# A change to a kernel

A Trainium2 kernel in raw Bass. Each change is traced through the code before it is run; then its result is given, and at the end why.

## The inputs

From the reference program:

~~~python
D_MODEL = 1024
BATCH = 1
SEQ = 256
DEPTH = 1
DEC_BATCH = 8
DEC_SEQ = 1
PAST_LEN = 2048
PAGE_SIZE = 128
D_RNN = D_MODEL
RNN_HEADS = 16
RNN_BLOCK = D_RNN // RNN_HEADS
CONV_W = 4
RG_C = 8.0
SSD_EXPAND = 2
D_INNER = SSD_EXPAND * D_MODEL
SSD_HEAD_DIM = 64
SSD_HEADS = D_INNER // SSD_HEAD_DIM
SSD_GROUPS = 4
HEADS_PER_GROUP = SSD_HEADS // SSD_GROUPS
D_STATE = 128
SSD_CONV_DIM = D_INNER + 2 * SSD_GROUPS * D_STATE
CHUNK = 128
N_EXPERTS = 32
TOP_K = 4
D_EXPERT = D_MODEL
SWIGLU_LIMIT = 7.0
SWIGLU_ALPHA = 1.702
EXPERT_BLOCK = 128
EPS = 1e-6
IN_SPLITS = (D_RNN,
             2 * D_RNN,
             2 * D_RNN + D_INNER,
             2 * D_RNN + D_INNER + SSD_CONV_DIM,
             2 * D_RNN + D_INNER + SSD_CONV_DIM + SSD_HEADS,
             2 * D_RNN + D_INNER + SSD_CONV_DIM + SSD_HEADS + D_MODEL)
N_IN = IN_SPLITS[-1] + D_MODEL
kernel_name = 'hybrid_rglru_ssd_moe_step'
~~~

The reference program's inputs, by name, type and shape:

~~~text
x_prompt: float32 [1, 256, 1024]
x_sample: float32 [8, 1, 1024]
state_lru_conv: float32 [1, 8, 3, 1024]
state_lru_h: float32 [1, 8, 1024]
state_ssd_conv: float32 [1, 8, 3, 3072]
state_ssd: float32 [1, 8, 32, 64, 128]
norm_mix: float32 [1, 1024]
w_in: float32 [1, 1024, 9248]
conv_lru_w: float32 [1, 4, 1024]
conv_lru_b: float32 [1, 1024]
w_rg: float32 [1, 16, 64, 64]
b_rg: float32 [1, 16, 64]
w_ig: float32 [1, 16, 64, 64]
b_ig: float32 [1, 16, 64]
lam: float32 [1, 1024]
w_proj_a: float32 [1, 1024, 1024]
conv_ssd_w: float32 [1, 4, 3072]
conv_ssd_b: float32 [1, 3072]
dt_bias: float32 [1, 32]
a_log: float32 [1, 32]
d_skip: float32 [1, 32]
ssd_norm: float32 [1, 2048]
w_proj_b: float32 [1, 2048, 1024]
w_out: float32 [1, 1024, 1024]
norm_ffn: float32 [1, 1024]
w_router: float32 [1, 1024, 32]
b_router: float32 [1, 32]
w_gate_up: float32 [1, 32, 1024, 2048]
b_gate_up: float32 [1, 32, 2048]
w_down: float32 [1, 32, 1024, 1024]
b_down: float32 [1, 32, 1024]
norm_final: float32 [1024]
~~~

## The kernel

This version passes the check below. Parts that the changes do not touch are left out, as marked.

~~~python
from contextlib import ExitStack
import concourse.bass as bass
from concourse import mybir
from concourse.alu_op_type import AluOpType as ALU
ACT = mybir.ActivationFunctionType
F32 = mybir.dt.float32
U32 = mybir.dt.uint32
I32 = mybir.dt.int32
AXX = mybir.AxisListType.X
P = 128
D = 1024
KT = D // P
# ... lines 13 to 20 left out
HEADS, HD, GROUPS, NS = 32, 64, 4, 128
HPG = HEADS // GROUPS
E, TOPK, SLOTS = 32, 4, 64
# ... lines 24 to 27 left out
NCONV = 32
GATE, Z, GA, GB, NPLAIN = 0, 8, 24, 32, 40
# ... lines 30 to 32 left out
FILLED = sum(map(len, FILL))
SLOT = 2048
NSLOT = 12
WIDE = 2 * SLOT
MSLOT = 8
ROUND = 2
QUADS = E // 4
QUAD = 4 * SLOTS
PAIR = 2 * SLOTS
PAIRS = E // 2
CHUNKS = 12
WARM = 14
def build(nc, a):
    with ExitStack() as ctx:
# ... lines 47 to 50 left out
        ring = sb("ring", [P, NSLOT * SLOT])
        pc_t = sb("plain_conv", [P, (NPLAIN + NCONV) * NT])
        plain_t, conv_t = pc_t[:, 0:NPLAIN * NT], pc_t[:, NPLAIN * NT:(NPLAIN + NCONV) * NT]
        xT_t = sb("xT", [P, KT * NT])
        exn_t = sb("exn", [P, SLOT + KT * NT])
        ex_t, xnT_t = exn_t[:, 0:SLOT], exn_t[:, SLOT:SLOT + KT * NT]
        ident = sb("ident", [P, P])
        ones = sb("ones", [P, P])
        before = sb("before", [P, P])
# ... lines 60 to 67 left out
        plain = plain_t[:, :].rearrange("p (t n) -> p t n", n=NT)
# ... lines 69 to 71 left out
        stream = [ring[:, s * SLOT:(s + 1) * SLOT] for s in range(NSLOT)]
        wide = [ring[:, s * WIDE:(s + 1) * WIDE] for s in range(6)]
        wide += [exn_t[:, 0:WIDE], pc_t[:, NPLAIN * NT - SLOT:NPLAIN * NT + SLOT]]
        A0 = 4 * SLOT
# ... lines 76 to 79 left out
        x_sq = [arena(T0, D), arena(T0 + D, D), arena(T0 + 2 * D, D)]
        x_diag = arena(T0 + 3 * D, 3 * P).rearrange("p (t n) -> p t n", n=P)
        rows_c = arena(T0 + 3 * D + 3 * P, P)
        ssq0, rms0 = small[:, 136:139], small[:, 140:143]
        lru = [arena(T0 + i * KT * NT, KT * NT).rearrange("p (t n) -> p t n", n=NT) for i in range(3)]
        x_rows = plain_t[:, 0:3 * D].rearrange("p (t d) -> p t d", d=D)
        hist_rows = plain_t[:, 3 * D:7 * D]
        rows_a = plain_t[:, 7 * D:7 * D + P]
        rows_b = plain_t[:, 7 * D + P:7 * D + 2 * P]
        h0_rows = plain_t[:, 7 * D + 2 * P:8 * D + 2 * P]
        gw = plain_t[:, GB * NT:GB * NT + 16 * P].rearrange("p (g t c) -> p g t c", g=2, t=KT)
        b_rg, b_ig, lam = vec[:, 0:8], vec[:, 8:16], vec[:, 16:24]
        ssd_norm, n_ffn, n_mix, dskip = vec[:, 24:40], vec[:, 40:48], vec[:, 48:56], vec[:, 56:72]
        sp4, sp8n = vec[:, 72:80], vec[:, 80:88]
        lt = [small[:, 8 * i:8 * i + 8] for i in range(5)]
        h0T = small[:, 64:128].rearrange("p (t b) -> p t b", b=TS)
        dsk = small[:, 128:130]
        dt_b, a_log, a_neg = hv[:, 0:1], hv[:, 1:2], hv[:, 2:3]
        xd = arena(0, 2 * 2048).rearrange("p (c h q) -> p c h q", c=2, h=HEADS)
        b_tok = arena(4096, 1024).rearrange("p (c g n) -> p c g n", c=2, g=GROUPS)
        s0T = arena(5120, 2048)
        fin_st = arena(7168, 1024).rearrange("p (r t n) -> p r t n", r=2, t=4)
        m_dec = [arena(o, 1024).rearrange("p (h q) -> p h q", h=HPG) for o in (8192, T0 + 5248)]
        yT = arena(T0, 16 * NT).rearrange("p (t n) -> p t n", n=NT)
        c_dec = [arena(o, 1024).rearrange("p (h q) -> p h q", h=HPG) for o in (T0 + 4224, 4096)]
        xw = [arena(o, 1536).rearrange("p (w h q) -> p w h q", w=3, h=HPG) for o in (T0 + 5248, T0)]
        cb = plain_t[:, GA * NT:GA * NT + 1024].rearrange("p (c g q) -> p c g q", c=2, g=GROUPS)
        hist_out = plain_t[:, Z * NT:Z * NT + 4096]
        h_out_t = plain_t[:, GB * NT:GB * NT + 1024]
        tok = small[:, 384:512].rearrange("p (w h) -> p w h", w=4)
        last = small[:, 512:576].rearrange("p (c h) -> p c h", c=2)
        wdec = small[:, 576:672].rearrange("p (w h) -> p w h", w=3)
        tmp_s = small[:, 192:384]
        dtw = [lru[i // 4][0:HEADS, i % 4 * 2, :] for i in range(8)]
        rstd = rstd_t[:, :].rearrange("p (w n) -> p w n", n=NT)
        dtT, acT, daT = rstd[0:HEADS, 1, :], rstd[0:HEADS, 2, :], rstd[0:HEADS, 3, :]
        diag = hv[:, 0:64]
        st = [v.rearrange("p (l n) -> p l n", n=NS)
              for v in (conv_t[:, LX * NT:LX * NT + 2048], arena(0, 2048), arena(2048, 2048), arena(T0 + 4224, 2048))]
        early_st = arena(5120, 2048).rearrange("p (l n) -> p l n", n=NS)
        def outer_of(i):
            return outer[0 if i < 2 else i % 2]
        outer = [v.rearrange("p (l n) -> p l n", n=NS) for v in (ex_t[:, :], arena(4096, 2048))]
        bc_rows = plain_t[:, GA * NT + 1024:GA * NT + 2048]
        bc = [v.rearrange("p (b w n) -> p b w n", b=4, w=2) for v in (conv_t[:, BT * NT:BT * NT + 1024], arena(7168, 1024))]
        dt_s, da_s = rstd[:, 0, 0:TS], rstd[:, 0, TS:2 * TS]
        y_s = rstd[:, 0, 16:144].rearrange("p (l b) -> p l b", b=TS)
        x_s = small[:, 256:384].rearrange("p (l b) -> p l b", b=TS)
        xds = small[:, 256:384].rearrange("p (t b) -> p t b", b=TS)
        ys = small[:, 0:128].rearrange("p (t b) -> p t b", b=TS)
# ... lines 130 to 136 stand in the diff
        n_final = conv_t[:, 5 * D + PAIR + E + 2:6 * D + PAIR + E + 2]
        squares = ring[:, 0:3 * D].rearrange("p (t d) -> p t d", t=3)
        at = [6 * D + PAIR + E + 2]
        def scratch(*shape):
            size = 1
            for n in shape:
                size *= n
            v = conv_t[:, at[0]:at[0] + size]
            at[0] += size
            assert at[0] <= NCONV * NT
            if len(shape) == 1:
                return v
            names = "abc"[:len(shape)]
            return v.rearrange(f"p ({' '.join(names)}) -> p {' '.join(names)}", **dict(zip(names, shape)))
        logits, mark = scratch(3, E), scratch(3, E)
        slot_of = scratch(3, E + 2)
        top, top_i, top_f = scratch(3, 8), scratch(3, 8).bitcast(U32), scratch(3, TOPK)
        hot = scratch(3, TOPK, E)
        tmp_e, tmp_g, gates = scratch(E), scratch(3, E), scratch(3, E)
        gates_e = scratch(3, E)
        steps_f, rstd_u, gate_sum, ssq_p = scratch(MAXP), scratch(3), scratch(3), scratch(3)
        pg = rstd_t[:, 0:3 * P].rearrange("p (t w s) -> p t w s", t=3, w=2)
        pgt = rstd_t[:, 3 * P:3 * P + NT]
        pick_e = conv_t[:, 5 * D:5 * D + PAIR].rearrange("p (w s) -> p w s", w=2)
# ... lines 161 to 170 stand in the diff
        eps_col = small[:, 728:729]
        row_of = arena(6144, GROUPS * P).rearrange("p (g c) -> p g c", g=GROUPS)[0:GROUPS]
        y_rms = rstd[0:GROUPS, 0, :]
        ROWS = (P, P, TS)
        ac_dram = nc.dram_tensor("ac_dram", [HEADS, TP], F32, kind="Internal").ap()
        x_dram = nc.dram_tensor("x_dram", [HEADS * HD, TS], F32, kind="Internal").ap()
        y_dram = nc.dram_tensor("y_dram", [HEADS * HD, TS], F32, kind="Internal").ap()
        bc_dram = nc.dram_tensor("bc_dram", [TS, 2 * GROUPS * NS], F32, kind="Internal").ap()
        ps = [ctx.enter_context(nc.psum_tensor(f"bank{i}", [P, 512], F32)) for i in range(8)]
        uses = [(f"x{k}", "s") for k in range(4)] + [("vec", "v")] + [(f"x{k}", "s") for k in (4, 5)] + [("rs0", "v")]
        uses += [(f"x{k}", "s") for k in (6, 7)]
        uses += [("hist0", "v"), ("hist1", "v"), ("h0", "v"), ("dt", "v"), ("tok", "v")]
        uses += [(f"ho{q}", "s") for q in range(8)]
        uses += [(f"xs{c}{g}", "v") for c in range(2) for g in range(GROUPS)]
        uses += [(f"bt{c}", "s") for c in range(2)] + [(f"cb{c}", "s") for c in range(2)]
        uses += [("smp", "v"), ("bc0", "s"), ("bc1", "s")]
        uses += [(f"{r}{t}", "s") for t in range(KT) for r in ("rg", "ig")] + [(f"hl{q}", "s") for q in range(2)]
        for g in range(GROUPS):
            uses += [(f"s0{g}", "s"), (f"fs{g}", "s")]
        uses += [(f"y{c}{g}", "v") for c in range(2) for g in range(GROUPS)]
        uses += [("gn", "s")] + [(f"gb{g}", "v") for g in range(GROUPS)]
        index = {name: n for n, (name, _) in enumerate(uses)}
        assert len(index) == len(uses)
        nth = {name: sum(w == who for _, w in uses[:index[name]]) for name, who in uses}
        def bank(name):
            return ps[2 + index[name] % 6]
        filled, emptied = sem("psum_filled"), {"v": sem("psum_emptied_by_dve"), "s": sem("psum_emptied_by_act")}
        def open_bank(name):
            if index[name] >= 6:
                prev, who = uses[index[name] - 6]
                nc.tensor.wait_ge(emptied[who], nth[prev] + 1)
            return bank(name)
        def take_bank(eng, name):
            eng.wait_ge(filled, index[name] + 1)
# ... lines 205 to 211 stand in the diff
            pick_e_ready pick_ready sum_half rms_ready router_loaded sg_ready silu_done smp_ready sq_sum sqrt_done
            sq0_ready ssq0_set st_done u_ready u_filled u_taken usq_ready part_ready urms_ready rstd_ready ug_ready vec_loaded vec_set w_used wdec_exp wdec_in wr_scaled logits_filled rank0_filled rank0_taken rank12_filled total_filled
            pick0_ready nffx_loaded
            x_var x_diag xs_back xs_out xn_ready xt_filled xt_ready xw_ready y_copied y_final y_step y_stored ys_back ys_out
            ysq_ready ysum_ready ypair_ready columns_set rows_set yr_ready yz_ready z_silu""".split()
        S = {name: sem(name) for name in names}
        st_loaded, st_stored = [sem(f"st_loaded{i}") for i in range(4)], [sem(f"st_stored{i}") for i in range(4)]
        place = [(2, 1), (0, 1), (1, 1), (0, 2), (2, 2), (3, 1), (1, 2), (0, 3)]
        m_spread, c_spread = [sem(f"m_spread{i}") for i in range(2)], [sem(f"c_spread{i}") for i in range(2)]
        x_loaded = [sem(f"x_loaded{t}") for t in range(3)]
        bc_landed = [sem(f"bc_landed{i}") for i in range(2)]
# ... lines 223 to 229 stand in the diff
        p_rows = [ps[0:2], ps[2:4], ps[6:8]]
        p_gu = [ps[0:2], ps[2:4]]
        landed = [sem(f"stream_landed{i}") for i in range(4)]
        dve_step, pool_step = sem("dve_step"), sem("pool_step")
        def linker(eng, step):
            count = [0]
            def link(ins):
                count[0] += 1
                ins.then_inc(step, 1)
                eng.wait_ge(step, count[0])
            return link
        def mm(out, w, x, start, stop):
            return nc.tensor.matmul(out, w, x, start=start, stop=stop)
        block = ctx.enter_context(nc.Block())
        @block.sync
        def _(sp):
            sp.dma_start(x_rows[:, 0, :], a["x_prompt"][0, 0:P, :]).then_inc(x_loaded[0], 16)
            sp.dma_start(x_rows[0:TS, 2, :], a["x_sample"][:, 0, :]).then_inc(x_loaded[2], 16)
            for name, r, n in (("lam", 56, 8), ("ssd_norm", 64, 16)):
                sp.dma_start(rows_b[r:r + n, :], a[name].rearrange("o (t c) -> (o t) c", c=P)).then_inc(S["vec_loaded"], 16)
            for name, r in (("b_rg", 40), ("b_ig", 48)):
                sp.dma_start(rows_b[r:r + 8, :].rearrange("t (h j) -> t h j", h=2),
                              a[name][0].rearrange("(t h) j -> t h j", h=2)).then_inc(S["vec_loaded"], 16)
            sp.dma_start(dsk[0:16, :], a["d_skip"][0].rearrange("(t h) -> t h", h=2)).then_inc(S["dskip_loaded"], 16)
            w_in = a["w_in"][0].rearrange("(k p) c -> p k c", p=P)
            def load_small():
                sp.dma_start(dt_b, a["dt_bias"][0].rearrange("(h o) -> h o", o=1)).then_inc(S["heads_loaded"], 16)
                sp.dma_start(a_log, a["a_log"][0].rearrange("(h o) -> h o", o=1)).then_inc(S["heads_loaded"], 16)
                sp.dma_start(hist_rows[0:24, 0:3072], a["state_ssd_conv"][0].rearrange("b j c -> (b j) c")).then_inc(S["hist_loaded"], 16)
                sp.dma_start(hist_rows[0:24, 3072:4096], a["state_lru_conv"][0].rearrange("b j c -> (b j) c")).then_inc(S["hist_loaded"], 16)
                sp.dma_start(h0_rows[0:TS, :], a["state_lru_h"][0]).then_inc(S["hist_loaded"], 16)
                sp.dma_start(n_ffn_x.rearrange("p (k s) -> p k s", s=2),
                              a["norm_ffn"][0].rearrange("(k p s) -> p k s", p=P, s=2)).then_inc(S["nffx_loaded"], 16)
                sp.wait_ge(S["gates_zeroed"], 1)
                for w, name in enumerate(("w_rg", "w_ig")):
                    for h in range(2):
                        sp.dma_start(gw[64 * h:64 * h + 64, w, :, 64 * h:64 * h + 64],
                                      a[name][0].rearrange("(t h) i j -> h i t j", h=2)[h]).then_inc(S["gates_loaded"], 16)
                sp.dma_start(arena(T0 + 3 * KT * NT, KT * HEADS).rearrange("p (k c) -> p k c", k=KT),
                              a["w_in"][0].rearrange("(k p) c -> p k c", p=P)[:, :, DT_COL:DT_COL + HEADS]).then_inc(S["heads_loaded"], 16)
            free_at, tiles = [0] * 4, 0
            for col in W_COL:
                if col == W_COL[1]:
                    load_small()
                for s in range(4):
                    if free_at[s]:
                        sp.wait_ge(S["acc_ready"], free_at[s])
                    sp.dma_start(stream[s].rearrange("p (k c) -> p k c", k=KT),
                                 w_in[:, :, col + 256 * s:col + 256 * s + 256]).then_inc(landed[s], 16)
# ... lines 279 to 295 stand in the diff
                for c in range(D // width):
                    s = c % 4
                    sp.wait_ge(S["acc_ready"], free_at[s])
                    sp.dma_start(stream[s].rearrange("p (k c) -> p k c", k=k),
                                 wv[:, :, c * width:(c + 1) * width]).then_inc(landed[s], 16)
                    tiles += width // P
                    free_at[s] = tiles
                    if k == 2 * KT and c == 4:
                        sp.wait_ge(S["yz_ready"], GROUPS + 1)
# ... lines 305 to 339 stand in the diff
                for r in range(ROUND):
                    load_pair(ROUND * q + r, r, ROUND * q + r)
            for r in range(ROUND):
                load_pair(PAIRS - ROUND + r, r, PAIRS - ROUND + r, final=r == ROUND - 1)
            sp.wait_ge(S["passes_ready"], 1)
# ... lines 345 to 351 stand in the diff
                        load_pair(PAIRS * p + PAIRS - ROUND + r, r, PAIRS - ROUND + r, final=r == ROUND - 1)
            sp.wait_ge(S["out_ready"], 2)
            sp.dma_start(a["out_0"][0, 0:P, :], rows_out[:, 0, :]).then_inc(S["y_stored"], 16)
            sp.wait_ge(S["out_ready"], 4)
            sp.dma_start(a["out_0"][0, P:2 * P, :], rows_out[:, 1, :]).then_inc(S["y_stored"], 16)
            sp.wait_ge(S["out_ready"], 6)
            sp.dma_start(a["out_1"][:, 0, :], rows_out[0:TS, 2, :]).then_inc(S["y_stored"], 16)
            sp.wait_ge(S["y_stored"], 48)
        @block.gpsimd
        def _(pool):
            link = linker(pool, pool_step)
            nc.gpsimd.memset(ones[:, :], 1.0)
            link(nc.gpsimd.memset(ident[:, :], 0.0))
            nc.gpsimd.affine_select(out=ident[:, :], in_=ident[:, :], compare_op=ALU.not_equal, fill=1.0,
                                    base=0, pattern=[[-1, P]], channel_multiplier=1).then_inc(S["ident_set"], 1)
            nc.gpsimd.memset(gw, 0.0).then_inc(S["gates_zeroed"], 1)
            nc.gpsimd.memset(cmask[:, :], 0.0)
            link(nc.gpsimd.memset(before[:, :], 1.0))
            nc.gpsimd.affine_select(out=cmask[:, :], in_=cmask[:, :], compare_op=ALU.is_ge, fill=NEG,
                                    base=0, pattern=[[1, P]], channel_multiplier=-1)
            nc.gpsimd.affine_select(out=before[:, :], in_=before[:, :], compare_op=ALU.is_gt, fill=0.0,
                                    base=0, pattern=[[1, P]], channel_multiplier=-1)
            nc.gpsimd.iota(slot_no[:, :], pattern=[[1, (MAXP + 1) * SLOTS]], base=1, channel_multiplier=0,
                           allow_small_or_imprecise_dtypes=True)
            nc.gpsimd.iota(e_no[:, :], pattern=[[1, E]], base=0, channel_multiplier=0,
                           allow_small_or_imprecise_dtypes=True).then_inc(S["consts_set"], 1)
            def states(name, i):
                return a[name][0, i].rearrange("h (u l) n -> (h u) l n", u=P // HEADS)
            def state_of(i):
                return st[place[i][0]] if i else early_st
            def load_state(i):
                nc.gpsimd.dma_start(state_of(i), states("state_ssd", i)).then_inc(st_loaded[place[i][0]], 16)
            def store_state(i):
                pool.wait_ge(S["st_done"], i + 1)
                nc.gpsimd.dma_start(states("out_9", i), state_of(i)).then_inc(st_stored[place[i][0]], 16)
            def wait_stored(i):
                pool.wait_ge(st_stored[place[i][0]], 16 * place[i][1])
            def outer_product(i):
# ... lines 390 to 400 left out
            def load_bc(half):
                for g in range(GROUPS):
                    src = bc_dram[4 * half:4 * half + 4, :].rearrange("b (w g n) -> g b w n", w=2, g=GROUPS)[g]
                    nc.gpsimd.dma_start(bc[half][32 * g:32 * g + 32], src.unsqueeze(0).to_broadcast([32, 4, 2, NS])).then_inc(bc_landed[half], 16)
# ... lines 405 to 458 left out
        def _(act):
# ... lines 460 to 480 left out
            def take_tiles(first, end):
                for t in range(first, end):
# ... lines 483 to 497 left out
            act.wait_ge(S["dt_z"], 1)
            nc.scalar.activation(dtw[1], dtw[1], ACT.Exp, scale=-1.0).then_inc(S["dt_exp"], 1)
# ... lines 500 to 603 left out
            first = 48 + FILLED
            take_tiles(first, first + 2)
            outer_product(4)
            take_tiles(first + 2, first + 3)
            act.wait_ge(bc_landed[1], 64)
            outer_product(5)
            take_tiles(first + 3, first + 5)
            outer_product(6)
            take_tiles(first + 5, first + 7)
            outer_product(7)
            take_tiles(first + 7, first + 8)
            act.wait_ge(S["acc_emptied"], 56)
            nc.scalar.activation(plain[:, Z:Z + 16, :], plain[:, Z:Z + 16, :], ACT.Silu).then_inc(S["z_silu"], 1)
            take_tiles(first + 8, first + 9)
# ... lines 618 to 620 left out
            for g in range(GROUPS):
                square_gated((4 * g, 4 * g + 4), slice(0, TP), g + 1)
                if g % 2:
                    take_tiles(first + 9 + g // 2, first + 10 + g // 2)
            take_tiles(first + 11, 74)
            square_gated((0, 16), slice(TP, NT), GROUPS + 1)
# ... lines 627 to 634 left out
            act.dma_start(w_router, a["w_router"][0].rearrange("(k p) e -> p k e", p=P)).then_inc(S["router_loaded"], 16)
# ... lines 636 to 639 left out
            act.dma_start(y_out[0:E, :], a["b_down"][0]).then_inc(S["bias_loaded"], 16)
            def square_u(t, h):
                act.wait_ge(S["u_filled"], 3 * h + t + 1)
                nc.scalar.activation(u_junk[t][h][0:ROWS[t], :], p_u[t][h][0:ROWS[t], :], ACT.Square,
                                     accum_out=ssq_h[0:ROWS[t], t, h:h + 1]).then_inc(S["usq_ready"], 1)
            def root_u(t):
                act.wait_ge(S["part_ready"], t + 1)
                act.wait_ge(S["usq_ready"], 4 + t)
                nc.scalar.activation(ssq[0:ROWS[t], t:t + 1], ssq_h[0:ROWS[t], t, 1:2], ACT.Sqrt, bias=ssq_p[0:ROWS[t], t:t + 1],
                                     scale=1.0 / D).then_inc(S["urms_ready"], 1)
# ... lines 650 to 654 left out
            for h in range(2):
                for t, n in enumerate(ROWS):
                    act.wait_ge(S["rstd_ready"], t + 1)
                    nc.scalar.activation(u_tok[0:n, t, 512 * h:512 * h + 512], p_u[t][h][0:n, :], ACT.Copy,
# ... lines 659 to 682 left out
            nc.scalar.copy(y_out[:, 0:1], y_out[:, 0:1]).then_inc(S["y_copied"], 1)
            act.wait_ge(S["passes_ready"], 1)
            n_passes = act.value_load(passes[0:1, 0:1], min_val=1, max_val=MAXP)
            def take_pair(p, quad, u, r, final=False, first=False):
                i = PAIRS * p + 2 * quad + r
                g = QUADS * p + quad + 1
                if first:
# ... lines 690 to 699 left out
                if not (final and r):
                    if not final:
                        take_gathered(g, 1 - u, 2 * r)
                    take_hidden(2 * i + 1, 1)
                    if not final:
                        take_gathered(g, 1 - u, 2 * r + 1)
                    act.wait_ge(S["w_used"], CHUNKS * i + CHUNKS)
                    for h in range(2):
                        ins = nc.scalar.copy(y_out[:, 512 * h:512 * h + 512], p_y[h][:, :])
# ... lines 709 to 713 left out
                nc.scalar.copy(y_out[:, 0:512], p_y[0][:, :]).then_inc(S["y_half_copied"], 1)
            with act.Fori(0, n_passes) as p:
                with act.If(p > 0):
                    for b in range(2):
                        take_xt(QUADS * p, 0, b, p_first[b], True)
                take_pair(p, 0, 0, 0, first=True)
                take_pair(p, 0, 0, 1)
                with act.Fori(0, QUADS // 2 - 1) as q:
                    for u in range(2):
                        for r in range(ROUND):
                            take_pair(p, 2 * q + 1 + u, 1 - u, r)
                for r in range(ROUND):
                    take_pair(p, QUADS - 1, 1, r, True)
            def square_rows(t, h):
                n = ROWS[t]
                act.wait_ge(S["fin_filled"], 6 * n_passes + (3 * h + t))
                nc.scalar.activation(squares[0:n, t, 512 * h:512 * h + 512], p_rows[t][h][0:n, :],
                                     ACT.Square, accum_out=ssq_h[0:n, t, h:h + 1]).then_inc(S["sq_sum"], 1)
            def root_rows(t):
# ... lines 733 to 735 left out
                nc.scalar.activation(ssq[0:n, t:t + 1], ssq_h[0:n, t, 1:2], ACT.Sqrt, bias=ssq_p[0:n, t:t + 1],
                                     scale=1.0 / D).then_inc(S["fin_rms"], 1)
# ... lines 738 to 746 left out
        def _(pe):
            pe.wait_ge(S["ident_set"], 1)
            def turn(out, src, k):
                return nc.tensor.transpose(out, src, ident[0:k, 0:k])
# ... lines 751 to 775 left out
            def in_tile(g, t):
                slot, m = t // 2, t % 2
                if m == 0:
                    pe.wait_ge(landed[slot], 16 * g + 16)
                first = isinstance(g, int) and g == t == 0
                if not first:
                    pe.wait_ge(S["acc_emptied"], 8 * g + t - 1)
                for k in range(KT):
                    w = stream[slot][:, 256 * k + P * m:256 * k + P * m + P]
                    if first:
# ... lines 786 to 788 left out
            def in_groups(g0, n):
# ... lines 790 to 792 left out
                else:
                    with pe.Fori(g0, g0 + n) as g:
# ... lines 795 to 807 left out
            pe.wait_ge(S["dskip_spread"], 1)
# ... lines 809 to 819 left out
            for w, src in enumerate((dtT, dtT, acT, acT)):
                turn(b[:, HEADS * w:HEADS * w + HEADS], src[:, CHUNK * (w % 2):CHUNK * (w % 2) + CHUNK], HEADS)
# ... lines 822 to 840 left out
            for c in range(2):
                b = open_bank(f"cb{c}")
                for g in range(GROUPS):
                    w = slice(CHUNK * c, CHUNK * c + CHUNK)
                    ins = mm(b[:, P * g:P * g + P], conv[:, BT + g, w], conv[:, CT + g, w], True, True)
                ins.then_inc(filled, 1)
            pe.wait_ge(S["ex_set"], 1)
# ... lines 848 to 899 left out
            def project(g0, k_tiles, x_of, tiles0, first=0, end=8, ready=None):
                per = 16 // k_tiles
                for t in range(first, end):
# ... lines 903 to 910 left out
                    for k in range(k_tiles):
                        if t == 0 and ready:
                            pe.wait_ge(*ready(k))
                        width = SLOT // k_tiles
# ... lines 915 to 934 left out
            def logits_step(k):
                pe.wait_ge(S["acc2_emptied"], KT + k + 1)
                for t, n in enumerate(ROWS):
                    mm(p_logits[0:n, E * t:E * t + E], xT[:, k, P * t:P * t + n], w_router[:, k, :], False, False)
# ... lines 939 to 981 left out
            mm(p_total[:, 0:E], ones[:, :], mark[:, 0, :], True, False).then_inc(S["fin_filled"], 5)
            mm(p_total[:, 0:E], ones[:, :], mark[:, 1, :], False, False)
            mm(p_total[:, 0:E], ones[0:TS, :], mark[0:TS, 2, :], False, True).then_inc(S["total_filled"], 1)
            u_cols = u_tok.rearrange("p t (k i s) -> p t k s i", i=P, s=2)
            def gather_part(out, c, t):
                return mm(out, u_cols[0:ROWS[t], t, c // 2, c % 2, :], pick[0:ROWS[t], t].rearrange("p w s -> p (w s)"), t == 0, t == 2)
            def gather(out, c):
                for t in range(3):
                    ins = gather_part(out[:, QUAD * (c % 2):QUAD * (c % 2) + QUAD], c, t)
                if c % 2:
                    ins.then_inc(S["xt_filled"], 1)
            def first_part(c, t):
                ins = gather_part(p_first[c // 2][c % 2][:, 0:QUAD], c, t)
                if t == 2 and c % 2:
                    ins.then_inc(S["xt_filled"], 1)
            pe.wait_ge(S["u_taken"], 4)
            for t in range(3):
                pe.wait_ge(S["pick0_ready"], t + 1)
                for c in range(4):
                    first_part(c, t)
            pe.wait_ge(S["passes_ready"], 1)
            n_passes = pe.value_load(passes[0:1, 0:1], min_val=1, max_val=MAXP)
            pe.wait_ge(S["u_taken"], 6)
            def turn_hidden(m):
                pe.wait_ge(S["ha_ready"], m + 1)
                cols = ha.rearrange("p (i s) -> p s i", s=4)
                for c in range(4):
                    ins = turn(p_ht[:, P * c:P * c + P], cols[:, c, :], P)
                ins.then_inc(S["ht_filled"], 1)
            def combine(i, c):
                pe.wait_ge(S["comb_emptied"], KT * i + c + 1)
                mm(p_comb[c % 2][:, 0:NT], y_out[:, P * c:P * c + P], pgt, True, True).then_inc(S["comb_filled"], 1)
            def turn_rest(t):
                n = ROWS[t]
                for h in range(2):
                    for c in range(4):
                        mm(p_rows[t][h][0:n, P * c:P * c + P], xT[:, 4 * h + c, P * t:P * t + n], ident[:, :], c == 0, False)
            def add_last(t, h):
                n = ROWS[t]
                mm(p_rows[t][h][0:n, :], pgt[:, P * t:P * t + n], y_out[:, 512 * h:512 * h + 512], False, True).then_inc(S["fin_filled"], 1)
# ... lines 1022 to 1035 stand in the diff
                        mm(p_gu[x][n // 2][SLOTS * (n % 2):SLOTS * (n % 2) + SLOTS, :],
                           pick_e[E * n:E * n + E, x, :], e_bias[E * n:E * n + E, :], True, False)
                def gate_up(x, kk):
                    w = arrived(4 * x + kk)
                    for k in (2 * kk, 2 * kk + 1):
                        for n in range(4):
                            o = 2 * D * (k % 2) + 512 * n
                            ins = mm(p_gu[x][n // 2][SLOTS * (n % 2):SLOTS * (n % 2) + SLOTS, :],
                                     xt_at(u, k, QUAD)[:, PAIR * r + SLOTS * x:PAIR * r + SLOTS * x + SLOTS],
                                     w[:, o:o + 512], False, k == KT - 1)
                    ins.then_inc(S["w_used"], 1)
                def down(kk):
                    w = [arrived(KT + 2 * kk + x) for x in range(2)]
                    for c in range(4):
                        for h in range(2):
                            for x in range(2):
                                ins = down_part(w[x], x, kk, c, h)
                                if c == 3 and h:
                                    ins.then_inc(S["w_used"], 1)
                def down_part(w, x, kk, c, h):
                    return mm(p_y[h][SLOTS * x:SLOTS * x + SLOTS, :], ht[:, x, c, SLOTS * kk:SLOTS * kk + SLOTS],
                              w[:, D * c + 512 * h:D * c + 512 * h + 512], kk == c == 0, kk == 1 and c == 3)
                def down_last():
                    for x in range(2):
                        w = arrived(KT + 2 + x)
                        for c in range(4):
                            ins = down_part(w, x, 1, c, 0)
                    ins.then_inc(S["y_half"], 1)
# ... lines 1064 to 1070 stand in the diff
                            pe.wait_ge(S["y_half_copied"], p + 1)
                            add_last(0, 0)
                    add_last(1, 0)
                    pe.wait_ge(S["y_copied"], i + 2)
                    add_last(0, 1)
                    add_last(1, 1)
                    add_last(2, 0)
                    add_last(2, 1)
                filled_by_now = 4 * g + 4 + (0 if final else 2 * r)
                pe.wait_ge(S["pick_e_ready"], i + 1)
                if not first:
                    pe.wait_ge(S["xt_ready"], filled_by_now)
                bias(0)
                for kk in range(4):
                    if first:
                        pe.wait_ge(S["xt_ready"], 4 * g + kk + 1)
                    gate_up(0, kk)
                    if first and kk < 2:
                        for c in (4 + 2 * kk, 5 + 2 * kk):
                            gather(p_first[2 + kk][0], c)
                    if first and kk == 1:
                        with pe.If(p < 1):
                            pe.wait_ge(S["gates_set"], 3)
                            for t, n in enumerate(ROWS):
                                ins = turn(p_pg[0:E, P * t:P * t + n], gates_e[0:n, t, :], n)
                            ins.then_inc(S["pg_filled"], 1)
                    if kk == (2 if first else 0):
                        pe.wait_ge(S["y_copied"], i + 1)
                        pe.wait_ge(S["pgt_ready"], i + 1)
                    if not first:
                        combine(i, 2 * kk)
                        combine(i, 2 * kk + 1)
                    elif kk >= 2:
                        for c in range(3 * kk - 6, 3 * kk - 3):
                            combine(i, c)
                bias(1)
                for kk in range(4):
                    gate_up(1, kk)
                    if first and kk == 0:
# ... lines 1110 to 1120 left out
                if not final:
# ... lines 1122 to 1137 left out
                if final and r:
# ... lines 1139 to 1141 left out
                if final and r:
# ... lines 1143 to 1145 left out
            with pe.Fori(0, n_passes) as p:
                with pe.If(p > 0):
                    pe.wait_ge(S["pick_ready"], QUADS * p)
                    pe.wait_ge(S["y_copied"], PAIRS * p + 1)
# ... lines 1150 to 1152 left out
                pair(p, 0, 0, 0, first=True)
                pair(p, 0, 0, 1)
                with pe.Fori(0, QUADS // 2 - 1) as q:
                    for u in range(2):
                        for r in range(ROUND):
                            pair(p, 2 * q + 1 + u, 1 - u, r)
                for r in range(ROUND):
                    pair(p, QUADS - 1, 1, r, True)
        @block.vector
        def _(dve):
# ... lines 1163 to 1178 left out
            done("x_var", V.tensor_scalar(rms0, ssq0, 1.0 / D, EPS, ALU.mult, ALU.add))
# ... lines 1180 to 1195 left out
            dve.wait_ge(S["dskip_loaded"], 16)
            done("dskip_spread", V.tensor_copy(rows_c[0:16, :].rearrange("t (h j) -> t h j", h=2),
# ... lines 1198 to 1212 left out
            done("ex_set", V.tensor_copy(ex, ident[0:HEADS, 0:HEADS].unsqueeze(2).to_broadcast([HEADS, HEADS, P // HEADS])))
# ... lines 1214 to 1256 left out
            done("dt_z", V.tensor_tensor(e, e, z, ALU.max))
            dve.wait_ge(S["dt_exp"], 1)
# ... lines 1259 to 1261 left out
            for c in range(2):
                w = slice(CHUNK * c, CHUNK * c + CHUNK)
# ... lines 1264 to 1281 left out
            for c in range(2):
                for g in range(GROUPS):
                    b = take_bank(dve, f"xs{c}{g}")
                    hs = slice(HPG * g, HPG * g + HPG)
# ... lines 1286 to 1324 left out
            for g in range(GROUPS):
                hs = slice(HPG * g, HPG * g + HPG)
# ... lines 1327 to 1331 left out
            def ssd(c):
# ... lines 1333 to 1341 left out
                for g in range(GROUPS):
# ... lines 1343 to 1356 left out
                    for j in range(4):
                        t = 4 * g + j
                        w = slice(CHUNK * c, CHUNK * c + CHUNK)
# ... lines 1360 to 1369 left out
            def gate_tiles(tiles, cols):
                w = slice(*tiles)
# ... lines 1372 to 1378 left out
            for g in range(GROUPS):
                gate_tiles((4 * g, 4 * g + 4), slice(0, TP))
# ... lines 1381 to 1386 left out
            gate_tiles((0, 16), slice(TP, NT))
# ... lines 1388 to 1408 left out
            def pick_tokens(p, quad):
                ins = V.tensor_tensor(pick, slot_no[:, bass.ds(SLOTS * p, SLOTS)].unsqueeze(1).unsqueeze(1).to_broadcast([P, 3, 4, SLOTS]),
                                      slot_of[:, :, bass.ds(4 * quad, 4)].unsqueeze(3).to_broadcast([P, 3, 4, SLOTS]), ALU.is_equal)
# ... lines 1412 to 1417 left out
            done("wr_scaled", V.tensor_tensor(w_router, w_router, n_ffn.unsqueeze(2).to_broadcast([P, KT, E]), ALU.mult))
# ... lines 1419 to 1426 left out
            V.memset(y_out[E:2 * E, :], 0.0)
            done("comb_emptied", V.memset(y_out[SLOTS:P, :], 0.0))
            done("comb_emptied", V.memset(pgt, 0.0))
            for t in range(KT):
                dve.wait_ge(S["acc_ready"], 88 + t + 1)
                V.tensor_tensor(xT[:, t, :], xT[:, t, :], ps[t % 2][:, 0:NT], ALU.add).then_inc(S["acc2_emptied"], 1)
                if t == KT - 2:
                    for w, n in enumerate(ROWS):
                        dve.wait_ge(S["usq_ready"], w + 1)
                        done("part_ready", V.tensor_scalar(ssq_p[0:n, w:w + 1], ssq_h[0:n, w, 0:1], 1.0 / D, EPS, ALU.mult, ALU.add))
# ... lines 1437 to 1445 left out
            def mark_tokens(t0, n):
                w = slice(t0, t0 + n)
# ... lines 1448 to 1492 left out
            def swiglu(i, x):
                m = 2 * i + x
                dve.wait_ge(S["w_used"], CHUNKS * i + 4 * (x + 1))
# ... lines 1496 to 1503 left out
            with dve.Fori(0, n_passes) as p:
                def work(quad, r, final=False):
                    j = ROUND * quad + r
                    i = PAIRS * p + j
                    if r == 0:
                        dve.wait_ge(S["xt_filled"], 4 * (QUADS * p + quad) + 4)
                        pick_tokens(p + 1 if final else p, 0 if final else quad + 1)
# ... lines 1511 to 1519 left out
                    pick_experts(0 if final and r else j + 1)
                    if final and r:
                        dve.wait_ge(S["w_used"], CHUNKS * i + CHUNKS)
                        done("y_copied", V.tensor_copy(y_out[:, 512:D], p_y[1][:, :]))
                with dve.Fori(0, QUADS - 1) as q:
                    for r in range(ROUND):
                        work(q, r)
                work(QUADS - 1, 0, True)
                work(QUADS - 1, 1, True)
            def half_sum(t):
                n = ROWS[t]
                dve.wait_ge(S["sq_sum"], (1, 2, 5)[t])
                done("sum_half", V.tensor_scalar(ssq_p[0:n, t:t + 1], ssq_h[0:n, t, 0:1], 1.0 / D, EPS, ALU.mult, ALU.add))
            def scale_rows(t):
                n = ROWS[t]
                dve.wait_ge(S["fin_rms"], t + 1)
                done("scale_ready", V.reciprocal(ssq[0:n, t:t + 1], ssq[0:n, t:t + 1]))
                dve.wait_ge(S["scale_ready"], t + 1)
                for h in range(2):
                    w = slice(512 * h, 512 * h + 512)
                    done("out_ready", V.scalar_tensor_tensor(out=rows_out[0:n, t, w], in0=p_rows[t][h][0:n, :], scalar=ssq[0:n, t:t + 1],
                                                             in1=n_final[0:n, w], op0=ALU.mult, op1=ALU.mult))
            dve.wait_ge(S["final_loaded"], 16)
# ... lines 1543 to 1548 left out
_INS = ['x_prompt', 'x_sample', 'state_lru_conv', 'state_lru_h', 'state_ssd_conv', 'state_ssd', 'norm_mix', 'w_in',
        'conv_lru_w', 'conv_lru_b', 'w_rg', 'b_rg', 'w_ig', 'b_ig', 'lam', 'w_proj_a', 'conv_ssd_w', 'conv_ssd_b',
        'dt_bias', 'a_log', 'd_skip', 'ssd_norm', 'w_proj_b', 'w_out', 'norm_ffn', 'w_router', 'b_router',
        'w_gate_up', 'b_gate_up', 'w_down', 'b_down', 'norm_final']
_CONV = 3072
_OUTS = [(1, TP, D), (TS, 1, D), (1, 1, HIST, D), (1, 1, D), (1, 1, HIST, _CONV), (1, 1, HEADS, HD, NS),
         (1, TS, HIST, D), (1, TS, D), (1, TS, HIST, _CONV), (1, TS, HEADS, HD, NS)]
# ... lines 1556 to 1571 left out
~~~

## The check

Each version is built for the chip and then run in the instruction-level simulator with its race detector on. The run must end, and the outputs must be finite and agree with the reference within bounds. A version can fail by a data race, a semaphore race, a deadlock, NaN or inf, wrong values, a read of memory that it has not written, or a refusal by the build. The simulator fills memory that was never written with NaN and refuses most reads of bytes that still belong to an earlier tile. The race detector takes semaphore waits and drains, with what follows from them, as order. Queue order serves between TensorE's matmuls and transposes, except in the row-tile case below; on another engine it does not order a compute instruction's write after an earlier compute instruction's read, whatever the distance. It also counts as data races, when nothing orders them, two engines on one PSUM bank and 32-partition quadrant, reads included; two matmuls from different row tiles of one tiling mode into one bank and quadrant; and two Pool instructions in which different Q7 cores both read or both write the same 16 partitions, the cores being counted from each operand's start partition. A wait on an engine's compute instruction covers its earlier compute instructions. Most reads of SBUF or PSUM bytes last written under another tensor's name are refused, padding included.

## Change 1, to the kernel above

~~~diff
--- before.py
+++ after.py
@@ -130,7 +130,8 @@
         e_bias = plain_t[:, 0:512]
         g1, u1, sg, ha = (plain_t[:, 512 * i:512 * i + 512] for i in range(1, 5))
         ht = plain_t[:, 2560:3584].rearrange("p (w c s) -> p w c s", w=2, c=4)
-        y_out = plain_t[:, 3584:4608]
+        y_out = plain_t[:, 4608:5632]
+        lead = plain_t[:, 512:512 + WIDE]
         pick = plain_t[:, 6656:6656 + 3 * QUAD].rearrange("p (t w s) -> p t w s", t=3, w=4)
         u_tok = conv_t[:, SLOT:SLOT + 3 * D].rearrange("p (t d) -> p t d", t=3)
         rows_out = u_tok
@@ -161,10 +162,10 @@
         one_of = conv_t[:, 5 * D + PAIR:5 * D + PAIR + E + 2]
         most, passes_f, passes = scratch(1), scratch(1), scratch(1).bitcast(I32)
         ssq, ssq_h = scratch(3), scratch(3, 2)
-        xt_halves = [[plain_t[:, 4608:5632], plain_t[:, 5632:6656]], [plain_t[:, 7424:8448], scratch(1024)]]
+        xt_halves = [[plain_t[:, 7424:8448], plain_t[:, 5632:6656]], [plain_t[:, 3584:4608], scratch(1024)]]
         def xt_at(u, c, n):
             return xt_halves[u][c // 4][:, QUAD * (c % 4):QUAD * (c % 4) + n]
-        w_router = plain_t[:, 3 * D:3 * D + KT * E].rearrange("p (k e) -> p k e", k=KT)
+        w_router = plain_t[:, 5632:5632 + KT * E].rearrange("p (k e) -> p k e", k=KT)
         b_router = small[:, 672:704]
         n_ffn_x = small[:, 704:712]
         column_of = small[:, 712:728].rearrange("p (g c) -> p g c", g=GROUPS)
@@ -205,7 +206,7 @@
             return bank(name)
         names = """a_ready scale_ready y_half y_half_copied ac_stored acc2_emptied acc_emptied acc_ready bc_stored bias_loaded cdec_exp
             cdec_ready comb_emptied comb_filled consts_set conv_done conv_step da_exp dec_exp dec_in diag_ready
-            dskip_loaded dskip_spread dt_exp dt_z ex_set fin_filled fin_rms final_loaded half0_landed half1_landed fs_stored0 fs_stored1
+            dskip_loaded dskip_spread dt_exp dt_z ex_set fin_filled fin_rms final_loaded lead_landed half0_landed half1_landed fs_stored0 fs_stored1
             g1_ready ga_ready gated_ready gates_exp gates_in gates_loaded gates_set gates_zeroed gu_emptied h_ready
             ha_ready heads_loaded hist_loaded hist_stored hl_stored ht_filled ht_ready ident_set lam_abs lam_exp
             m_ready mark_ready merged_ready out_ready outer_ready passes_ready pg_filled pg_marked pg_ready pgt_ready
@@ -223,7 +224,7 @@
         w_landed = [sem(f"w_landed{i}") for i in range(MSLOT)]
         p_comb = ps[6:8]
         p_u = [[ps[2], ps[6]], [ps[3], ps[7]], [ps[4], ps[0]]]
-        u_junk = [[plain_t[:, o:o + 512] for o in pair] for pair in ((512, 1536), (1024, 2048), (2560, 4608))]
+        u_junk = [[u_tok[:, t, 512 * h:512 * h + 512] for h in range(2)] for t in range(3)]
         p_logits, p_rank0, p_rank12, p_total = ps[5], ps[1], ps[2], ps[1]
         p_first = [[ps[3], ps[4]], [ps[5], ps[6]], [ps[2], ps[2]], [ps[3], ps[3]]]
         p_xt, p_y, p_ht, p_pg = ps[0:4], ps[4:6], ps[6], ps[7]
@@ -279,17 +280,19 @@
                     tiles += 2
                     free_at[s] = tiles
             w_gu, w_dn = a["w_gate_up"][0], a["w_down"][0]
-            def load_chunk(j, c, slot):
+            def chunk_rows(j, c):
                 if c < KT:
                     k = c % 4
-                    src = w_gu[2 * j + c // 4, 2 * P * k:2 * P * k + 2 * P, :].rearrange("(p s) n -> p (s n)", s=2)
-                else:
-                    k = (c - KT) // 2
-                    src = w_dn[2 * j + c % 2, 4 * P * k:4 * P * k + 4 * P, :].rearrange("(p s) n -> p (s n)", s=4)
-                sp.dma_start(wide[slot], src).then_inc(w_landed[slot], 16)
-            def load_half(c, s):
-                src = w_gu[c // 4, 2 * P * (c % 4):2 * P * (c % 4) + 2 * P, :].rearrange("(p s) n -> p s n", s=2)[:, s, :]
-                sp.dma_start(wide[c][:, SLOT * s:SLOT * s + SLOT], src).then_inc(w_landed[c], 16)
+                    return w_gu[2 * j + c // 4, 2 * P * k:2 * P * k + 2 * P, :].rearrange("(p s) n -> p (s n)", s=2)
+                k = (c - KT) // 2
+                return w_dn[2 * j + c % 2, 4 * P * k:4 * P * k + 4 * P, :].rearrange("(p s) n -> p (s n)", s=4)
+            def load_chunk(j, c, slot):
+                sp.dma_start(wide[slot], chunk_rows(j, c)).then_inc(w_landed[slot], 16)
+            def load_lead(j):
+                sp.dma_start(lead, chunk_rows(j, 0)).then_inc(S["lead_landed"], 16)
+            def load_half(slot, s):
+                w = slice(SLOT * s, SLOT * s + SLOT)
+                sp.dma_start(wide[slot][:, w], chunk_rows(0, slot + 1)[:, w]).then_inc(w_landed[slot], 16)
             for w, k in ((a["w_proj_a"], KT), (a["w_proj_b"], 2 * KT), (a["w_out"], KT)):
                 width = SLOT // k
                 wv = w[0].rearrange("(k p) c -> p k c", p=P)
@@ -305,35 +308,41 @@
                         sp.wait_ge(filled, index["gb3"] + 1)
                         for n in range(4):
                             sp.wait_ge(st_stored[n], (48, 32, 32, 16)[n])
-                        for chunk in (2, 3):
-                            load_chunk(0, chunk, chunk)
+                        for slot in (2, 3):
+                            load_chunk(0, slot + 1, slot)
                         load_half(7, 1)
                         load_half(6, 0)
+                    if k == 2 * KT and c == 6:
+                        load_lead(0)
             sp.wait_ge(S["acc_ready"], 88)
-            for c in (4, 5):
-                load_chunk(0, c, c)
+            for slot in (4, 5):
+                load_chunk(0, slot + 1, slot)
             sp.wait_ge(S["merged_ready"], KT)
             load_half(7, 0)
             load_half(6, 1)
             for c in range(2):
                 sp.wait_ge(S["acc_ready"], free_at[2 * c + 1])
-                load_chunk(0, c, c)
+                load_chunk(0, c + 1, c)
             def load_down_half(j, x, h):
-                slot = MSLOT - 2 + x
+                slot = (ROUND * CHUNKS - 3 + x) % MSLOT
                 src = w_dn[2 * j + x, 4 * P:8 * P, :].rearrange("(p s) n -> p s n", s=4)[:, :, 512 * h:512 * h + 512]
                 sp.dma_start(wide[slot].rearrange("p (s n) -> p s n", s=4)[:, :, 512 * h:512 * h + 512],
                              src).then_inc(S[f"half{x}_landed"] if h else w_landed[slot], 16)
-            def load_pair(i, r, j, first=0, final=False):
+            def load_pair(i, r, j, first=0, final=False, leads=False):
                 for c in range(first, CHUNKS):
+                    if leads and c == 0:
+                        sp.wait_ge(S["w_used"], CHUNKS * i)
+                        load_lead(j)
+                        continue
                     sp.wait_ge(S["w_used"], CHUNKS * i + (c + 1 - MSLOT))
                     if final and c >= CHUNKS - 2:
                         load_down_half(j, c + 2 - CHUNKS, 0)
                     else:
-                        load_chunk(j, c, (CHUNKS * r + c) % MSLOT)
+                        load_chunk(j, c, (CHUNKS * r + c - 1) % MSLOT)
                 if final:
                     for x in range(2):
                         load_down_half(j, x, 1)
-            load_pair(0, 0, 0, first=MSLOT)
+            load_pair(0, 0, 0, first=MSLOT + 1)
             sp.dma_start(n_final, a["norm_final"].rearrange("(o d) -> o d", o=1).to_broadcast([P, D])).then_inc(S["final_loaded"], 16)
             load_pair(1, 1, 1)
             with sp.Fori(1, PAIRS // ROUND - 1) as q:
@@ -345,7 +354,9 @@
             n_passes = sp.value_load(passes[0:1, 0:1], min_val=1, max_val=MAXP)
             with sp.If(n_passes > 1):
                 with sp.Fori(1, n_passes) as p:
-                    with sp.Fori(0, PAIRS // ROUND - 1) as q:
+                    for r in range(ROUND):
+                        load_pair(PAIRS * p + r, r, r, leads=r == 0)
+                    with sp.Fori(1, PAIRS // ROUND - 1) as q:
                         for r in range(ROUND):
                             load_pair(PAIRS * p + ROUND * q + r, r, ROUND * q + r)
                     for r in range(ROUND):
@@ -1022,14 +1033,15 @@
             def pair(p, quad, u, r, final=False, first=False):
                 i = PAIRS * p + ROUND * quad + r
                 g = QUADS * p + quad
-                def chunk(c):
-                    n = CHUNKS * r + c
-                    rounds = ROUND * CHUNKS // MSLOT
-                    extra = 16 if n % MSLOT >= 6 else 0
-                    return n % MSLOT, 16 * rounds * g + 16 * (n // MSLOT + 1) + extra
                 def arrived(c):
-                    slot, landed_by = chunk(c)
-                    pe.wait_ge(w_landed[slot], landed_by)
+                    if first and c == 0:
+                        pe.wait_ge(S["lead_landed"], 16 * p + 16)
+                        return lead
+                    n = CHUNKS * r + c - 1
+                    slot, rounds = n % MSLOT, ROUND * CHUNKS // MSLOT
+                    per_pass = rounds * QUADS - (1 if slot == MSLOT - 1 else 0)
+                    halves = 1 if slot >= 6 else 0
+                    pe.wait_ge(w_landed[slot], 16 * per_pass * p + 16 * rounds * quad + 16 * (n // MSLOT + 1 + halves))
                     return wide[slot]
                 def bias(x):
                     for n in range(4):
@@ -1064,7 +1076,7 @@
                     for x in range(2):
                         pe.wait_ge(S[f"half{x}_landed"], 16 * p + 16)
                         for c in range(4):
-                            ins = down_part(wide[MSLOT - 2 + x], x, 1, c, 1)
+                            ins = down_part(wide[(ROUND * CHUNKS - 3 + x) % MSLOT], x, 1, c, 1)
                         ins.then_inc(S["w_used"], 1)
                         if x == 0:
                             pe.wait_ge(S["pgt_ready"], i + 2)
~~~

### Trace

1. Hunks in order.
 - Views: `y_out` moves to plain 4608:5632. New `lead` is plain 512:4608 (WIDE = 4096).
 - `xt_halves[0][0]` moves to 7424:8448 and `xt_halves[1][0]` to 3584:4608. `w_router` moves to 5632:5888.
 - Semaphore `lead_landed` is added.
 - `u_junk` becomes slices of `u_tok`.
 - SP: `chunk_rows`, `load_lead` and `load_half(slot, s)` appear. Each prefetched slot now holds chunk slot+1, and the lead loads at w_proj_b c == 6.
 - SP: down halves move to slots 5 and 6, `load_pair` uses slot `(CHUNKS*r+c-1)%MSLOT`, and later passes peel quad 0 with `leads`.
 - PE: `arrived` gets new counts, and the final half reads slots 5 and 6.

2. Map of plain (NT = 264, 10560 columns): GATE 0:2112, Z 2112:6336, GA 6336:8448, GB 8448:10560. In the expert phase: e_bias 0:512, g1/u1/sg/ha 512:2560, ht 2560:3584, xt[1][0] 3584:4608, y_out 4608:5632, xt[0][1] 5632:6656, pick 6656:7424, xt[0][0] 7424:8448. These are disjoint. `lead` deliberately covers g1 through xt[1][0]. wide[7] begins at 8512, so nothing meets it.

3. Slot contents, first trips. `load_chunk(0, slot + 1, slot)` fills slots 2, 3, 4, 5 with chunks 3 to 6, and `load_chunk(0, c + 1, c)` fills 0 and 1 with chunks 1 and 2. The halves put chunk 7 in slot 6 and chunk 8 in slot 7. Chunk 8 is w_dn, 4 rows by 1024 = 4096 columns, so the `[:, w]` slices of 2048 fit. PE for c = 1..8 computes n = c-1 = 0..7, the same slots. `load_pair(0,0,0,first=MSLOT+1)` continues with c = 9, n = 8, slot 0. It waits `w_used` 2, which is the count after chunks 0 and 1, and chunk 1 was slot 0's tenant. Correct.

4. Are reuse waits right elsewhere? Chunk c replaces the tenant eight chunks earlier and waits 12i+c-7. For r = 0, quad 1, c = 0: slot -1 % 8 = 7. The prior tenant is n = 15, that is r = 1, c = 4, whose use brings the count to 12(i-1)+5 = 12i-7. The wait is 12i-7. Exact. Across a pass, c = 1 goes to slot 0, last held by n = 16 (c = 5), used at 12i-6; the wait equals that. c = 7 goes to slot 6, last held by n = 22, used at 12i; it equals that too. c = 8 replaces n = 15, which is older still.

5. PE counts. Slot 0: n = 0, 8, 16 give 16, 32, 48 in quad 0, and 48 more each quad. Slot 6 has one extra half: n = 6 waits 32, both halves, so neither half's partial increments can satisfy it. Slot 7 in quad 0 has n = 7 and 15 only: 32, then 48. In quad 1 n = -1 has -1//8 = -1, giving 48+16*(0+1) = 64, the next load. Last quad: 336+16*(1+1+1) = 384 for n = 15. Actual increments are 23 loads plus one extra half, 24*16 = 384. `per_pass` = 23 for slot 7 and 24 for the others, so pass 1, n = 7 waits 368+32 = 400 = 384+16. Agreed.

6. Final pair. c = 10 and 11 with r = 1 are n = 21 and 22, slots 5 and 6. `(ROUND * CHUNKS - 3 + x) % MSLOT` is 21 % 8 = 5 and 22 % 8 = 6, in both SP and PE. Only h = 0 increments `w_landed`; h = 1 uses `half{x}_landed`. Slot 5 therefore counts 24 loads a pass, as the formula says. No mismatch there.

7. Lead across passes. SP waits `w_used` 12*PAIRS*p, then loads; PE waits `lead_landed` 16p+16. The final pair's last two `w_used` increments come from its h = 1 down matmuls, later on PE than the reads of ha, xt[1] and ht. The g1/u1/sg readers precede ha_ready, hence ht and those matmuls. The next pass first writes xt[0], outside lead. Can the wait deadlock? All chunks of the final pair, halves included, are issued before this wait, so PE can reach 12i. `quad` and `r` peeling covers quads 0, then 1..6, then 7: eight in all.

8. Who overwrites lead while PE still reads it? DVE swiglu waits `CHUNKS * i + 4 * (x + 1)`, so 4 for the first, after gate_up(0,0). sg, ha and ht follow from that. xt[1] is written by ACT from gathers for the next quad; the printed early gathers, c = 4..7, belong to xt[0] and come after gate_up(0,0) too. The bodies of take_gathered and the later gather are left out, but a copy from such a gather needs its `xt_filled`, and that matmul follows the lead read in PE order.

9. The first lead DMA, at c == 6 of w_proj_b, lands on GATE columns 512:2112 and Z columns to 4608. Is Z dead? At c == 4 SP waited `yz_ready` GROUPS+1, matching the five gate_tiles calls, and `filled` for gb3; ACT's squares and DVE's sums over Z come after `yz_ready`, so it is the gb3 wait that must cover them. Is GATE dead? At c == 6 SP waited acc_ready free_at[2], set by w_proj_b c = 2: 83, counting w_proj_a as ending at 80. The project that would consume GATE is then finished. Where the merged tiles feeding w_out live is left out. They cannot be in xnT or GB, since `load_half(6, 1)` and `load_half(7, 0)` overwrite those right after merged_ready. If they lay in GATE the lead would race. Nothing printed puts them there, and GA in place is as open. This stays an unseen point.

10. `u_junk` on u_tok, conv 2048:5120. ACT writes junk, then later the real u_tok. Queue order alone is not relied on: root_u waits `usq_ready` 4+t, with squares ordered h-major, so both squares of t are complete; rstd_ready, derived through urms_ready, then precedes the real write. Row counts match `ROWS`.

11. `w_router` and `y_out` remain inside old Z columns (5888 < 6336). Their ACT DMAs sit after `square_gated((0, 16), ..., GROUPS + 1)`. DVE's memset of y_out comes after wr_scaled, which needs the router loaded, so its own z reads are covered. w_router shares 5632:5888 with xt[0][1]; the logits that read it precede marks, picks and gathers on PE, and ACT's copy follows xt_filled. xt[0][0] on GA is first written after w_out for the same reason.

12. Legality: lead is an SBUF slice used as a moving operand exactly as wide[slot] is, in 512-column pieces. `squares` covers ring 0:3072, in slot 0, whose last tenant n = 16 is finished before the final sums. One more semaphore is added.

13. Weighing: slot rotation, counts and pass wrap agree at every tried point. The riskiest access is the lead DMA over GATE and Z, closed by the waits at c == 4 and acc_ready 83 as far as the printed lines show, with the merged tiles' home the remaining doubt. A race there would be the failure to expect; a pass is the likelier forecast.

Verdict before the run: it passes the check (chance of passing: 77 in 100).

### Result

The version passed the check. It also gave the right result on a Trainium2 chip.

## Why change 1 passed

A near version failed with a data race:

~~~text
RaceCondition: Single-core race (core 0)
WRITE(plain_conv) without proper synchronization with prior op WRITE(plain_conv) that updates router_loaded to 16, but this WRITE only waited on router_loaded >= 0. Both are SDMA packets (numbered per (queue, engine) ring, over the whole run, in the order their producers registered them): prior is packets on HWDGE queue of Activation (qActDynamicHW) engines 0,1,2,3,4,5,6,7,8,9,10,11,12,13,14,15 (#20 on engine 0); current is packets on HWDGE queue of SP (qSPDynamicHW) engines 0,1,2,3,4,5,6,7,8,9,10,11,12,13,14,15 (#69 on engine 0): different DMA queues, and nothing but a waited semaphore orders [cut]
[cut]
~~~

From that version to this one:

~~~diff
--- before.py
+++ after.py
@@ -166,5 +166,5 @@
         def xt_at(u, c, n):
             return xt_halves[u][c // 4][:, QUAD * (c % 4):QUAD * (c % 4) + n]
-        w_router = plain_t[:, 3 * D:3 * D + KT * E].rearrange("p (k e) -> p k e", k=KT)
+        w_router = plain_t[:, 5632:5632 + KT * E].rearrange("p (k e) -> p k e", k=KT)
         b_router = small[:, 672:704]
         n_ffn_x = small[:, 704:712]
~~~

The tightest place is the first `load_lead(0)`. It writes `lead`, `plain_t[:, 512:512 + WIDE]`, that is columns 512 to 4608, while the projections still run. SP issues it at `c == 6` of w_proj_b, after `yz_ready` GROUPS+1 and acc_ready 83. Neither wait covers the router load, which ACT issues on its own queue and which counts on `router_loaded`.

The new `w_router` at `plain_t[:, 5632:5632 + KT * E]`, columns 5632 to 5888, lies outside `lead`. So does `y_out`, which takes the `b_down` DMA and starts at 4608, where `lead` ends. The new `u_junk` on `u_tok` likewise takes ACT's square outputs off plain columns inside `lead`.

The near version kept `w_router` at `3 * D`, columns 3072 to 3328, inside `lead`. The message names two writes of plain_conv: Activation's, which updates `router_loaded`, and one on SP's queue that waited only for `router_loaded >= 0`. In the printed SP block only `load_lead` writes those columns after the early `hist_rows` load, so the SP write is the lead load. The rule is in the message and in the Trainium skill's DMA page: different queues give no order, only a waited semaphore does. In the passing kernel before the change SP loaded nothing over 512 to 4608 at that stage, so ACT's router load at 3072 was safe from it. Slot order and landing counts also agree.

The trace in hindsight. Steps 9 and 11 carried the forecast, but the decisive pair was not set side by side: step 11 tested `w_router` (5632 to 5888) against Z and xt[0][1], not against `lead` (512 to 4608). Steps 1 and 2 hold the numbers that separate them.

Recounted: slot 7 gets 23 loads plus one half, 384, and pass 1 waits for 400; the `c == 6` wait is 83.

Step 9 rested on left-out lines for the merged tiles and hist_out, step 8 for take_gathered, step 11 for the wait before `wr_scaled`. The passing run settles that these raised no fault in the schedule run. How many passes that run took is not printed, so the wrap beyond the first is not shown by it.

To carry over. When a prefetch is moved into a region that earlier phases also use, list every DMA from another queue into those columns during that phase, and check for each either disjoint columns or a waited completion semaphore.
